# A change to a kernel

A Trainium2 kernel in raw Bass. Each change is traced through the code before it is run; then its result is given, and at the end why.

## The inputs

From the reference program:

~~~python
D_MODEL = 1024
BATCH = 1
SEQ = 256
DEPTH = 2
N_MEM = 256
EPS = 1e-6
NEG_INF = -1e30
Q_BLOCK = 128
DIFF_HEADS = 8
DIFF_QK_DIM = 64
DIFF_V_DIM = 2 * DIFF_QK_DIM
DIFF_QK_WIDTH = 2 * DIFF_HEADS * DIFF_QK_DIM
DIFF_WIDTH = DIFF_HEADS * DIFF_V_DIM
DIL_GROUPS = ((128, 1), (512, 4), (2048, 16))
N_DIL_GROUPS = len(DIL_GROUPS)
DIL_HEADS = 4
DIL_HEAD_DIM = 128
DIL_WIDTH = DIL_HEADS * DIL_HEAD_DIM
DIL_QKV_WIDTH = N_DIL_GROUPS * DIL_WIDTH
MEM_HEADS = 4
MEM_HEAD_DIM = 128
MEM_WIDTH = MEM_HEADS * MEM_HEAD_DIM
N_BRANCH = 3
REL_BUCKETS = 32
REL_MAX_DIST = 1024
N_BIAS_HEADS = DIFF_HEADS + N_DIL_GROUPS * DIL_HEADS
IN_SIZES = (DIFF_QK_WIDTH, DIFF_QK_WIDTH, DIFF_WIDTH, DIFF_WIDTH,
            DIL_QKV_WIDTH, DIL_QKV_WIDTH, DIL_QKV_WIDTH, DIL_WIDTH,
            MEM_WIDTH, MEM_WIDTH, N_BRANCH * D_MODEL)
N_IN = sum(IN_SIZES)
DEPTH_2 = 4
N_MIXERS = 3
HEAD_DIM = 64
RMS_EPS = 1e-6
SWA_Q_HEADS = D_MODEL // HEAD_DIM
SWA_KV_HEADS = SWA_Q_HEADS // 4
def setup_inputs(seed=0):
    out = dict(first_inputs(seed))
    for name, value in second_inputs(seed + 1).items():
        if name != "x":
            out[name + "_2"] = value
    return out
def setup_inputs(seed=0):
    import zlib
    import numpy as np
    out = dict(_drawn_inputs(seed))
    spreads = {}
    factors = {'g_norm': 3.313,
     'g_mem': 8.0,
     'swa_sinks_2': 8.0,
     'gla_b_gate_2': 5.036,
     'gla_head_norm_2': 5.271}
    for name, (base, spread) in spreads.items():
        noise = np.random.default_rng([zlib.crc32(name.encode()), seed]).standard_normal(out[name].shape)
        drawn = base * np.exp(spread * noise) if base else spread * noise
        out[name] = __import__('jax').numpy.asarray(drawn.astype(out[name].dtype))
    for name, factor in factors.items():
        out[name] = (out[name] * factor).astype(out[name].dtype)
    return out
~~~

## The kernel

This version passes the check below. Parts that the changes do not touch are left out, as marked.

~~~python
import math
from contextlib import ExitStack
import numpy as np
import concourse.bass as bass
from concourse import mybir
F32 = mybir.dt.float32
F32R = mybir.dt.float32r
ALU = mybir.AluOpType
ACT = mybir.ActivationFunctionType
AXX = mybir.AxisListType.X
P = 128
D = 1024
# ... lines 13 to 15 left out
EPS = 1e-6
# ... lines 17 to 20 left out
NSPL = 7
# ... lines 22 to 76 left out
    up = (j[:, None] <= j[None, :]).astype(np.float32)
# ... lines 78 to 88 left out
    def up(self, event, by=1):
        name = event[0]
        self.n[name] = self.n.get(name, 0) + by
        if self.real:
            assert self.value[event] == self.n[name], event
        else:
            assert event not in self.value, event
            self.value[event] = self.n[name]
        return self.handle(name), by
    def at(self, event):
        if self.real:
            return self.handle(event[0]), self.value[event]
        return self.handle(event[0]), 0
class Engine:
    def __init__(self, e):
        self.e, self.met = e, {}
    def wait_ge(self, sem, value):
        if self.e is not None and self.met.get(id(sem), 0) < value:
            self.met[id(sem)] = value
            self.e.wait_ge(sem, value)
    def then_inc(self, sem, by):
        return self
# ... lines 111 to 114 left out
    def activation(self, out, a, func, bias=0.0, scale=1.0, accum=None):
        return self.e.activation(out, a, func, bias=bias, scale=scale, accum_out=accum) if self.e else self
    def tensor_copy(self, out, a):
        return self.e.tensor_copy(out, a) if self.e else self
    def tensor_tensor(self, out, a, b, op):
        return self.e.tensor_tensor(out, a, b, op) if self.e else self
    def tensor_scalar(self, out, a, s1, s2, op0, op1=None):
        if not self.e:
            return self
        return self.e.tensor_scalar(out, a, s1, None, op0) if op1 is None else self.e.tensor_scalar(out, a, s1, s2, op0, op1)
    def scalar_tensor_tensor(self, out, a, s, b, op0, op1):
        return self.e.scalar_tensor_tensor(out=out, in0=a, scalar=s, in1=b, op0=op0, op1=op1) if self.e else self
    def tensor_reduce(self, out, a, op, negate=False):
        return self.e.tensor_reduce(out, a, AXX, op, negate=negate) if self.e else self
    def reciprocal(self, out, a):
        return self.e.reciprocal(out, a) if self.e else self
# ... lines 131 to 136 left out
        self.ps, self.S, self.W = ps, S, W
# ... lines 138 to 141 left out
        self.ps, self.S, self.W = s.ps[:, k, :], s.S[:, 520 * k:520 * k + 514], s.W[:, 768 * k:768 * k + 512]
# ... lines 143 to 145 left out
        self.hi, self.lo = hi, lo
        self.tok = [[[], []] for _ in range(8)]
        self.tok_hi = [[[], []] for _ in range(8)]
        self.free = [[] for _ in range(8)]
# ... lines 150 to 160 left out
        self.A, self.b0 = A, b0
        self.hi, self.lo = A.hi[:, b0:8, :], A.lo[:, b0:8, :]
# ... lines 163 to 182 left out
        self.i, self.r, self.ld, self.n, self.ada, self.ends, self.land = i, r, ld, n, ada, None, 0
class Memory:
    def __init__(self, nc, ctx, I, C, out):
        def sb(name, shape, dt=F32):
            return ctx.enter_context(nc.sbuf_tensor(name, shape, dt))
        self.I, self.C, self.out = I, C, out
        self.raw = sb("raw", [P, NRAW, 2, 512])
        self.whi = sb("whi", [P, NSPL, 2, 512], F32R)
        self.wlo = sb("wlo", [P, NSPL, 2, 512], F32R)
        self.X = sb("X", [P, 2, D])
# ... lines 193 to 209 left out
        self.S = [sb(f"S{j}", [P, 1040]) for j in range(2)]
        self.W = [sb(f"W{j}", [P, 1536]) for j in range(2)]
        self.GB = [ctx.enter_context(nc.psum_tensor(f"G{i}", [P, 512], F32)) for i in range(4)]
        self.AB = [ctx.enter_context(nc.psum_tensor(f"A{i}", [P, 2, 512], F32)) for i in range(2)]
        self.kvs = nc.dram_tensor("kv_scratch", (2, P, D), F32, kind="Internal").ap()
        self.mrows = nc.dram_tensor("mod_rows", (4, 64, P), F32, kind="Internal").ap()
        self.scratch = nc.dram_tensor("bias_scratch", (20, 64, 512), F32, kind="Internal").ap()
def cseg(w, r0, nk, segs):
    res, at = [], 0
    for c0, n in segs:
# ... lines 220 to 292 left out
def turning(key):
    name, last = key[0], key[-1]
# ... lines 295 to 320 left out
class Order:
    def __init__(self, M, tally, eng):
        self.M, self.e, self.at, self.up = M, Engine(eng), tally.at, tally.up
        self.HT, self.OT = TA(M.HTh, M.HTl), TA(M.OTh, M.OTl)
# ... lines 325 to 328 left out
        self.pfree, self.pbusy = [[] for _ in range(NB)], [False] * NB
        self.smn, self.nid = 0, 0
        self.pend, self.live, self.place, self.age = [], [None] * 2, list(self.slots), 0
        self.stream = weight_stream(M.I)
        self.piece, self.half, self.halves, self.adaq, self.held, self.steps = 0, 0, [], [], 0, 0
        self.raw_free, self.todo, self.freed, self.landed = [[] for _ in range(NRAW)], [], [-9] * NRAW, -9
        self.spl_free = [[] for _ in range(NSPL)]
        self.acc = None
        self.modq, self.mod_ev, self.deferred, self.scr, self.step = [], {}, [], [], None
        self.bias_free, self.bias_at = [[] for _ in range(6)], list(range(6))
        self.w16_free = []
        self.mkvb = []
        self.later, self.rests, self.early, self.soon, self.seats = [], [], None, [], False
        self.seat, self.clk, self.loose = None, {"PE": 0, "DVE": 0, "ACT": 0}, []
        self.afree, self.aheld, self.bclk = [[] for _ in range(4)], [False] * 4, [0] * 8
    def h_none(self, *a):
        pass
    h_load = h_memset = h_piece = h_split = h_rest = h_ada = h_ada_tr = h_ada_sum = h_ada_mod = h_mm = h_mm1 = h_none
# ... lines 347 to 353 stand in the diff
        return sem, self.nid
    def gbank(self):
        if self.seats:
            g = min((self.bclk[g], self.gage[g], g) for g in range(4) if not self.gheld[g])[2]
            self.gage[g], self.bclk[g] = max(self.gage) + 1, max(self.bclk[g], self.clk["PE"]) + 0.7
            return g
# ... lines 360 to 362 left out
    def smc(self, n):
        if self.smn % SM + n > SM:
            self.smn += SM - self.smn % SM
        a = self.smn % SM
        self.smn += n
        return self.M.sm[:, a:a + n]
    def blk(self, n):
        return Blk(self, n)
    def mk_blk(self, n):
        def fits():
            return any(not any(self.pbusy[k:k + n]) for k in range(NB - n + 1)) and (
                self.pbusy.count(False) >= n + 2 or not self.busy())
        if self.seats and self.busy() and not fits():
            self.advance(lambda: fits() or not self.busy())
        return Blk(self, n)
    def busy(self):
        return bool(self.pend) or bool(self.loose) or any(x is not None for x in self.live)
    def spend(self, engine, us, ready=0):
# ... lines 381 to 406 left out
    def advance(self, done=None):
        while done is None or not done():
# ... lines 409 to 444 left out
            at, _, engine, us, bank, u = min(can, key=lambda x: x[:2])
# ... lines 446 to 460 left out
    def heads(self, name, t, bias=False, **kw):
# ... lines 462 to 464 left out
        for kc in range(w):
# ... lines 466 to 551 left out
        p.ends = self.spend("ACT", 1.05, p.land)
# ... lines 553 to 560 left out
        done = ("ve_ada", p.ada)
# ... lines 562 to 575 left out
        for k, (_, n, _) in enumerate(self.halves):
# ... lines 577 to 601 left out
    def take(self, key, ahead=True):
        if ahead:
            self.refill()
        elif not self.halves:
            self.refill(1)
        k, n, lo = self.halves.pop(0)
        assert k == key, (k, key)
        for p in [p for p in self.todo if p.ada is None and p.n == n]:
            self.put(p)
        self.held += 1
        self.steps += 1
        return n, lo
    def give(self, n, used):
        self.held -= 1
        self.spl_free[n % NSPL] = [used]
    def ada_sums(self, age=6, least=1):
        while self.adaq and self.steps - self.adaq[0][4] >= age and self.gheld.count(False) > least:
            l, u, b, acc, _ = self.adaq.pop(0)
# ... lines 620 to 623 left out
            tot, added = self.smc(4), ("ac_ada", (l, u))
# ... lines 625 to 638 left out
        tr, have = self.new("pe_tr"), self.new("ac_tr")
# ... lines 640 to 649 left out
        b.tok = [self.load("POOL", f"mr{l}_{c}", b.a, src.unsqueeze(0).to_broadcast([P, D]), b.w + [self.mod_ev[l]])]
# ... lines 651 to 657 left out
        for _ in range(2):
# ... lines 659 to 700 left out
        done = self.new("ve_ev")
        self.spend("DVE", 0.7, self.spend("ACT", 0.62, self.clk["PE"]))
        self.h_silu(blk.a[:, g * 512:g * 512 + 512], ps[:, :], full, blk.w, self.new("ac_ev"), done)
        blk.tok = blk.tok + [done]
        return [done]
    def load(self, queue, name, dst, src, waits=()):
# ... lines 707 to 709 left out
    def mean(self, t, N):
        q, done = self.smc(1), self.new("ve_n")
        self.h_mean(q, N.n4[:, 2 * t:2 * t + 1], N.n4[:, 2 * t + 1:2 * t + 2], N.sq[t], done)
        return q, done
    def rstd(self, q, have, r=None):
        r = self.smc(1) if r is None else r
        done = self.new("po_r")
        self.h_pow(q, r, have, done)
        return r, done
    def square(self, N, t, u, src, ready, tmp):
        done = self.new("ac_sq")
# ... lines 721 to 726 left out
        c, done = slice(u * 512, u * 512 + 512), self.new("ve_n")
        self.h_xa(N.row[t].a[:, c], src, N.A.a[:, c], ready, N.A.tok + N.row[t].w, done)
        N.row[t].tok = N.row[t].tok + [done]
    def row_gain(self, name, src, queue="POOL"):
        b = self.mk_blk(4)
        b.tok = [self.load(queue, name, b.a, src.unsqueeze(0).to_broadcast([P, D]), b.w)]
        return b
    def rstd_of(self, ss, n, mult, ready):
        ms, r = self.smc(n), self.smc(n)
        mean, done = self.new("ve_n"), self.new("po_r")
# ... lines 737 to 739 left out
        g, tr = self.gbank(), self.new("pe_tr")
        self.h_tr(g, src, ready, self.gfree[g], tr)
        return g, tr
    def affine(self, t, c, g, tr, scol, bcol, ctok, hn=False):
        tmp, have = self.mk_blk(2), self.new("ac_tr" if c else "ve_tr")
# ... lines 745 to 747 left out
    def split_tr(self, t, c, g, dst, tmp, have, const=1.0):
        hi, lo = self.new("ac_tr"), self.new("ve_tr")
# ... lines 750 to 757 left out
    def to_T(self, src, ready, dst, scol=None, bcol=None, const=1.0, ctok=(), nk=8, hn=False):
# ... lines 759 to 791 left out
    def normed(self, N, factor=None):
# ... lines 793 to 822 left out
    def setup(self):
        M, I, C = self.M, self.M.I, self.M.C
# ... lines 825 to 907 left out
        for r, _ in u["bias"]:
# ... lines 909 to 1056 left out
        done = [self.new("ve_n"), self.new("ve_n")]
# ... lines 1058 to 1062 left out
        M, I, memb, b0, d0, self.trmem = self.M, self.M.I, self.memb, self.mk_blk(8), [], []
# ... lines 1064 to 1076 left out
        self.xtok = [[self.tx], [self.tx]]
# ... lines 1078 to 1083 left out
        N, d1 = Norm(self, self.gn), [None, None]
# ... lines 1085 to 1118 left out
    def layer1(self, l):
        M, I = self.M, self.M.I
        HT, OT, gemm = self.HT, self.OT, self.gemm
# ... lines 1122 to 1179 left out
        for hf in range(2):
            vb = self.mk_blk(4)
            gemm(HT, 0, ("diff", l, hf, 2), D, "TT", self.ev_copy(vb))
            gb = self.mk_blk(4)
# ... lines 1184 to 1198 left out
        def gate_of(i, u):
            gb = self.mk_blk(4)
# ... lines 1201 to 1208 left out
        def y_of(key, b0, K, u, gb, first):
            last = []
            def ev(g, ps, full):
# ... lines 1212 to 1216 left out
                added = None if first else self.new("ve_ev" if end else "po_ev")
# ... lines 1218 to 1226 left out
        for u in range(2):
            gb = gate_of(2, u)
# ... lines 1229 to 1231 left out
        for u in range(2):
            gb = gate_of(1, u)
# ... lines 1234 to 1239 left out
        N = Norm(self, self.row_gain("gn1", I["g_norm"][1]) if l == 0 else None)
        def resid(u):
            def ev(t, ps, full):
                read = self.residual(None, u, t, ps[:, :], full, N, l == 0 and u * t == 1)
# ... lines 1244 to 1257 left out
        last = self.apart(HT, ("wo", l, 1), resid(1))
# ... lines 1259 to 1262 left out
        gb = self.row_gain("gf", I["g_final"])
        N2 = self.modulated(0, 0)
        xg, by_gain = [self.mk_blk(4) for _ in range(2)], [[], []]
# ... lines 1266 to 1273 left out
        def both_norms(t):
            m, have = self.mean(t, N)
            q, sums, total = self.smc(2), self.new("ve_n"), self.new("ve_n")
            self.h_mean2(q, m, N2.n4[:, 2 * t:2 * t + 1], N2.n4[:, 2 * t + 1:2 * t + 2], N2.sq[t], have, sums, total)
            r2 = self.rstd(q[:, 1:2], total)
            r1[t] = self.rstd(m, have)
# ... lines 1280 to 1282 left out
        def make(t):
            part = then(t)
            r, tr = r1[t]
            for u in range(2):
                c, done = slice(u * 512, u * 512 + 512), self.new("ve_n")
                self.h_by(M.X[:, t, c], xg[t].a[:, c], r, [tr] + by_gain[t], done)
                self.xtok[t] = self.xtok[t] + [done]
            xg[t].release(self.xtok[t])
# ... lines 1291 to 1303 stand in the diff
        xs = self.M.X[:, t, u * 512:u * 512 + 512]
        if gb is None:
            self.h_addx(xs, ps, full, list(self.xtok[t]), added)
            read = added
        else:
            self.h_resid(xs, tmp, ps, gb.a[:, u * 512:u * 512 + 512], full, gb.tok, list(self.xtok[t]), read, added)
        N.nx[t].append(added)
        def sums():
            self.square(N, t, u, xs, added, tmp)
            if N.B is not None:
                self.times_gain(N, t, u, xs, added)
# ... lines 1315 to 1318 left out
        return [read]
    def swa_head(self, l):
        M, j = self.M, l // 3
# ... lines 1322 to 1327 left out
        def rope_bank(ps, t, blk, c0, nh, full):
            tmp = self.blk(2)
            read, done = self.new("ve_ev"), self.new("po_ev")
# ... lines 1331 to 1340 left out
        def ev_kv(t, ps, full):
            read, done = rope_bank(ps, t, kvb, t * 512, 4, full)
# ... lines 1343 to 1349 left out
    def sit(self, pairs, spare, three=True, slack=0.1):
# ... lines 1351 to 1365 left out
    def swa_layer(self, l):
# ... lines 1367 to 1374 left out
        for u in range(2):
# ... lines 1376 to 1379 left out
            def ev_q(t, ps, full, u=u, qt=qt, q=q, qT=qT):
                at = self.spend("DVE", 1.5, self.clk["PE"]) + 1.5
                read, done = rope_bank(ps, t, qt[t], 0, 8, full)
# ... lines 1383 to 1407 left out
        lo = self.new("ve_ev")
# ... lines 1409 to 1413 left out
        g, full = self.gbank(), self.new("pe_nar")
# ... lines 1415 to 1420 left out
    def gla_layer(self, l):
        M, V, R, st = self.M, [self.glaV, None], [None, None], {"n": [0, 0]}
# ... lines 1423 to 1427 left out
        aT, wg, bgt, tmp = self.mk_blk(1), self.mk_blk(2), self.mk_blk(2), self.mk_blk(4)
        tw = self.load("POOL", "wgu", wg.a[0:16, :], M.I["gla_w_gate_up_2"][0], wg.w)
        tb = self.load("POOL", "bgt", bgt.a, M.I["gla_b_gate_2"].to_broadcast([P, 512]), bgt.w)
        g, full = self.narrow()
        F = {"g": g, "full": full, "aT": aT, "wg": wg, "tw": tw, "bgt": bgt, "tb": tb, "la": la, "tmp": tmp}
        self.h_glaz(0, F)
        self.gfree[g] = [("ve_gla", 0)]
        def gate():
# ... lines 1436 to 1453 left out
        for h in range(4):
# ... lines 1455 to 1462 left out
            give = [keep[-1].release] if h > 1 else []
# ... lines 1464 to 1483 left out
        def end():
            self.rise()
            last = [x for t in range(2) for x in self.OT.tok[7][t]]
# ... lines 1487 to 1495 left out
        M, vb, st = self.M, [self.foxv, None], {"t": [], "n": [0, 0]}
# ... lines 1497 to 1500 left out
        g, full = self.narrow()
        F = {"g": g, "full": full, "zt": zt, "fb": fb, "tbf": tbf, "z8": z8, "cum": cb.a, "tcm": tcm}
# ... lines 1503 to 1518 left out
        done = []
# ... lines 1520 to 1553 left out
    def out_proj(self, l, end):
# ... lines 1555 to 1574 left out
        gb = self.mod_row(l, 16)
        N = self.modulated(l, 1)
        ws = {}
# ... lines 1578 to 1598 left out
        last = ([part(0, u, h) for u in range(2) for h in range(2)], [part(1, 0, 0)],
# ... lines 1600 to 1612 left out
    def ffn(self, l):
        M, OT = self.M, self.OT
# ... lines 1615 to 1634 left out
        for v in range(1, 11):
# ... lines 1636 to 1638 left out
            def ev(g, ps, full):
# ... lines 1640 to 1644 left out
                self.h_gu(1, ps[:, :], full, tmp, None, keep["g"], u, (b0, OT.waits(b0, 2)), hi, lo, v == 10)
# ... lines 1646 to 1650 left out
            if v == 6:
                gb = self.mod_row(l, 40)
# ... lines 1653 to 1663 left out
            if v == 8:
                N = self.modulated(l + 1, 0) if l < 3 else Norm(self, self.row_gain("fn", M.I["final_norm_2"]))
            if v < 10:
                down(v - 1)
        ws = {}
        def part(t, v, ns, late=False):
            def f():
# ... lines 1671 to 1680 left out
                def resid():
                    fr = self.residual(gb, ns[0], t, M.AB[t][:, ns[0], :], done, N, t == 1 and not late and l < 3)
                    self.slots[t].ps_free = fr if ns[0] == 0 else self.slots[t].ps_free + fr
                    if t and ns[0]:
                        gb.release(N.nx[0] + N.nx[1])
# ... lines 1686 to 1689 left out
            return f
        last = ([part(0, 8, (0, 1)), part(0, 9, (0, 1)), part(0, 10, (0,)), part(0, 10, (1,))],
                [part(1, 8, (0, 1)), part(1, 9, (0, 1))], [part(1, 10, (0,)), part(1, 10, (1,), l < 3)])
        if l < 3:
            head = (self.swa_head, self.gla_head, self.fox_head)[(l + 1) % 3](l + 1)
            self.turn(last, self.normed(N), head)
            return None
# ... lines 1697 to 1705 stand in the diff
    def run(self):
        M = self.M
        self.setup()
        for l in range(2):
            self.layer1(l)
        for l in range(4):
# ... lines 1712 to 1715 left out
        self.h_end(stored, self.scr)
class Apart:
    def __init__(self, o, A, key, evac):
        self.o, self.A, self.key, self.evac, self.steps, self.ns, self.g, self.ahead = o, A, key, evac, 4, [], None, True
# ... lines 1720 to 1730 left out
        n, lo = self.ns[i]
        done = (("pe_first", "pe_w")[t], n)
# ... lines 1733 to 1753 left out
        self.tok = []
    def release(self, toks):
        for j in range(self.k, self.k + self.n):
            self.o.pbusy[j] = False
            self.o.pfree[j] = list(toks)
class Norm:
    def __init__(self, o, A, B=None):
        self.n4, self.A, self.B, self.nx, self.sq, self.row = o.smc(4), A, B, [[], []], [[], []], [None, None]
# ... lines 1762 to 1764 left out
        self.S, self.W = a[:, 0:1024], a[:, 1024:2304]
        self.S_free = self.W_free = [x for r in o.bias_free for x in r]
class TensorE(Order):
    def three(self, o, a, w, start, stop):
        self.e.matmul(o, a[0], w[0], start, False)
        self.e.matmul(o, a[0], w[1], False, False)
        return self.e.matmul(o, a[1], w[0], False, stop)
    def h_mm(self, A, kb, s, lo, modes, gs, start, end, free, used, first):
        e, M = self.e, self.M
# ... lines 1774 to 1811 left out
        e, M = self.e, self.M
# ... lines 1813 to 1826 left out
    def h_ada_tr(self, g, b, acc, free, summed):
        e, M = self.e, self.M
        for t in free:
            e.wait_ge(*self.at(t))
        e.wait_ge(*self.at(acc))
# ... lines 1832 to 1836 left out
        e, M = self.e, self.M
# ... lines 1838 to 1843 left out
        e, M = self.e, self.M
# ... lines 1845 to 1850 left out
        e, M = self.e, self.M
# ... lines 1852 to 1859 left out
        e, M = self.e, self.M
# ... lines 1861 to 1867 left out
        e, M = self.e, self.M
# ... lines 1869 to 1872 left out
        e, M = self.e, self.M
# ... lines 1874 to 1877 left out
        e, M = self.e, self.M
# ... lines 1879 to 1886 left out
        e, M = self.e, self.M
# ... lines 1888 to 1894 left out
        e, M, HT = self.e, self.M, self.HT
# ... lines 1896 to 1899 left out
        for kc in range(8):
# ... lines 1901 to 1905 left out
        e, M = self.e, self.M
# ... lines 1907 to 1922 left out
        e, M = self.e, self.M
# ... lines 1924 to 1928 left out
    def h_down(self, b, s, lo, free, start, used):
        e, M, OT = self.e, self.M, self.OT
# ... lines 1931 to 1933 left out
        for t in range(2):
            a = (OT.hi[:, b, t * P:t * P + P], OT.lo[:, b, t * P:t * P + P])
            for n in range(2):
                mm = self.three(M.AB[t][:, n, :], a, (M.whi[:, s, n, :], M.wlo[:, s, n, :]), start, False)
        mm.then_inc(*self.up(used))
    def h_down1(self, t, ns, b, s, lo, end, done):
        e, M, OT = self.e, self.M, self.OT
        e.wait_ge(*self.at(lo))
        for x in OT.tok[b][t]:
            e.wait_ge(*self.at(x))
        a = (OT.hi[:, b, t * P:t * P + P], OT.lo[:, b, t * P:t * P + P])
# ... lines 1945 to 1950 stand in the diff
            b = u["b"]["lg", 0]
            lg = M.AB[b // 2 - 2]
            for x in u["q"].tok + u["k"].tok + self.bank_free(b) + self.bank_free(b + 1):
                e.wait_ge(*self.at(x))
            for t in range(2):
                for m in range(2):
                    c = j * 256 + t * P
# ... lines 1958 to 1981 left out
        e, M, sl, h, B = self.e, self.M, u["sl"], u["h"], u["B"]
# ... lines 1983 to 2008 left out
    def h_dil(self, u, what, kc):
        e, M, sl, hh, B = self.e, self.M, u["sl"], u["h"], u["B"]
        j = hh % 2
        W = sl.W[:, :].rearrange("p (n q) -> p n q", n=6)
# ... lines 2013 to 2040 left out
        e, M, sl, t = self.e, self.M, u["sl"], u["t"]
# ... lines 2042 to 2089 left out
        e, M, sl, h, t = self.e, self.M, u["sl"], u["h"], u["t"]
# ... lines 2091 to 2123 left out
        ps = self.bank_ps(b)
# ... lines 2125 to 2127 left out
class ScalarE(Order):
    def h_split(self, s, src, ld, free, hi):
# ... lines 2130 to 2133 left out
        e.activation(self.M.whi[:, s], src, ACT.Copy).then_inc(*self.up(hi))
    def h_copy(self, out, ps, full, free, done):
# ... lines 2136 to 2139 left out
        e.activation(out, ps, ACT.Copy).then_inc(*self.up(done))
    def h_silu(self, out, ps, full, free, tanh, done):
# ... lines 2142 to 2145 left out
        e.activation(out, ps, ACT.Tanh, scale=0.5).then_inc(*self.up(tanh))
    def h_tanh(self, out, ps, full, free, done):
# ... lines 2148 to 2151 left out
        e.activation(out, ps, ACT.Tanh, scale=0.5).then_inc(*self.up(done))
    def h_square(self, tmp, xs, added, out, done):
        e = self.e
        e.wait_ge(*self.at(added))
        for t in tmp.w:
            e.wait_ge(*self.at(t))
        e.activation(tmp.a, xs, ACT.Square, scale=1.0 / 32, accum=out).then_inc(*self.up(done))
    def h_cols(self, g, g2, vr, ab, ready, trs, tcols, tadb, th, tanh, tc8):
        e = self.e
        e.wait_ge(*self.at(tcols))
        e.activation(th, self.M.cols[:, COL["c"]:COL["c"] + 8], ACT.Tanh, scale=0.5).then_inc(*self.up(tanh))
# ... lines 2163 to 2166 left out
    def h_affine(self, g, tmp, c, hn, scol, bcol, tr, ctok, done):
# ... lines 2168 to 2172 left out
        for i in range(4):
            kc = i % 2 if hn else 4 * c + i
            a = e.activation(tmp.a[:, i * P:i * P + P], self.M.GB[g][:, i * P:i * P + P], ACT.Identity,
                             bias=0.0 if bcol is None else bcol[:, kc:kc + 1], scale=scol[:, kc:kc + 1])
        a.then_inc(*self.up(done))
    def h_split_tr(self, hi_ap, lo_ap, src, const, have, free, hi, lo):
# ... lines 2179 to 2182 left out
        e.activation(hi_ap, src, ACT.Copy, scale=1.0 if const is None else const).then_inc(*self.up(hi))
    def h_mod_T(self, g, b, l, free, ready, tr, have):
# ... lines 2185 to 2188 left out
        e.activation(b.a[0:64, 0:P], self.M.GB[g][0:64, 0:P], ACT.Copy).then_inc(*self.up(have))
    def h_kvT(self, g, t, kvb, ready, kT, free, tr, done):
# ... lines 2191 to 2193 left out
        e.activation(kT.a.rearrange("p (n c) -> p n c", n=4)[:, :, t * P:t * P + P],
                     self.M.GB[g][:, :].rearrange("p (n c) -> p n c", n=4), ACT.Copy).then_inc(*self.up(done))
    def h_qT(self, g, t, qt, ready, qT, free, tr, done):
        self.h_kvT(g, t, qt, ready, qT, free, tr, done)
    def h_w16(self, src, tl, hi, lo, prev):
# ... lines 2199 to 2202 left out
        e.activation(self.M.w16h, src, ACT.Copy).then_inc(*self.up(hi))
    def h_sel(self, b, tsel, done):
        self.e.wait_ge(*self.at(tsel))
        self.e.activation(self.M.sel[:, :], b.a[:, 0:16], ACT.Copy).then_inc(*self.up(done))
    def soft_log(self, tmp, ready, key):
        e = self.e
        e.wait_ge(*self.at(ready))
        e.activation(tmp, tmp, ACT.Exp, scale=-1.0).then_inc(*self.up(("ac_log", (key, 0))))
        e.wait_ge(*self.at(("ac_log", (key, 0))))
        e.activation(tmp, tmp, ACT.Ln, bias=1.0).then_inc(*self.up(("ac_log", (key, 1))))
# ... lines 2213 to 2216 left out
    def h_foxz(self, i, F):
        e, M = self.e, self.M
        if i == 1:
            self.soft_log(F["fb"].a[:, 64:96], ("ve_log", "fox"), "fox")
        elif i == 3:
            for t in [("pe_fox", 3)] + self.w16_free:
                e.wait_ge(*self.at(t))
            e.activation(M.w16[:, :], M.GB[F["g"]][:, 0:256], ACT.Copy).then_inc(*self.up(("ac_fox", 3)))
        elif i == 4:
            e.wait_ge(*self.at(("ve_fox", 4)))
            e.activation(M.w16[64:128, :], F["zt"].a[64:128, :], ACT.Copy).then_inc(*self.up(("ac_fox", 4)))
    def h_gu0(self, ps, tmp, act, full, free, tanh, gated, u):
# ... lines 2229 to 2232 left out
        e.activation(tmp.a[:, 0:256], ps[:, 0:256], ACT.Tanh, scale=0.5).then_inc(*self.up(tanh))
    def h_gu(self, part, ps, full, tmp, tanh, gated, u, dst, hi, lo, end):
        e, OT = self.e, self.OT
        if part == 0:
            e.wait_ge(*self.at(full))
            for t in tmp.w:
                e.wait_ge(*self.at(t))
            e.activation(tmp.a[:, 0:512], ps, ACT.Tanh, scale=0.5).then_inc(*self.up(tanh))
            return
        b0, free = dst
        e.wait_ge(*self.at(u))
        for t in free:
# ... lines 2245 to 2250 stand in the diff
            S4 = sl.S[:, 0:1024].rearrange("p (n k) -> p n k", n=4)
            e.wait_ge(*self.at(u.ev("ve", "max")))
            for n in range(4):
                ex = e.activation(S4[:, n, :], S4[:, n, :], ACT.Exp, bias=u["nm"][:, n:n + 1], accum=u["su"][:, n:n + 1])
            ex.then_inc(*self.up(u.ev("ac", "e")))
        elif what == "cp":
            for x in [u.ev("pe", "tr")] + sl.W_free:
                e.wait_ge(*self.at(x))
            e.activation(sl.W[:, 0:512], self.bank_ps(u["b"]["tr", 0]), ACT.Copy).then_inc(*self.up(u.ev("ac", "w")))
        elif what == "sq":
            e.wait_ge(*self.at(u.ev("pe", "pv")))
            for t in range(2):
                sq = e.activation(sl.W[:, 1024 + t * P:1024 + t * P + P], self.bank_ps(u["b"]["pv", 0])[:, t * P:t * P + P],
                                  ACT.Square, accum=u["ss"][:, t:t + 1])
            sq.then_inc(*self.up(u.ev("ac", "sq")))
    def h_mem(self, u, what):
        e, sl, h = self.e, u["sl"], u["h"]
        if what == "exp":
# ... lines 2269 to 2272 left out
            for t in range(2):
                ex = e.activation(S[:, t, :], p2[:, t, :], ACT.Exp, bias=u["nm2"][:, t:t + 1], scale=128 ** -0.5,
                                  accum=u["su"][:, t:t + 1])
            ex.then_inc(*self.up(u.ev("ac", "e")))
        elif what == "cp":
            for x in [u.ev("pe", "tr")] + sl.W_free:
                e.wait_ge(*self.at(x))
            e.activation(sl.W[:, 0:512], self.bank_ps(u["b"]["tr", 0]), ACT.Copy).then_inc(*self.up(u.ev("ac", "w")))
        elif what == "hi":
            self.round_head(u, h)
    def round_head(self, u, b):
# ... lines 2284 to 2286 left out
        e.activation(self.OT.hi[:, b, :], u["tmp"].a, ACT.Copy).then_inc(*self.up(u.ev("ac", "hi")))
    def h_dil(self, u, what, kc):
        e, sl = self.e, u["sl"]
        if what == "exp":
            e.wait_ge(*self.at(u.ev("ve", f"max{kc}")))
            e.activation(sl.S[:, 0:768], sl.S[:, 0:768], ACT.Exp, bias=u["nm"],
                         accum=u["su"]).then_inc(*self.up(u.ev("ac", f"e{kc}")))
        elif what == "cp":
# ... lines 2295 to 2298 left out
            W = sl.W[:, :].rearrange("p (n q) -> p n q", n=6)
            ps = self.bank_ps(u["b"]["tr", kc])[:, 0:(n1 - n0) * P].rearrange("p (n q) -> p n q", q=P)
            e.activation(W[:, n0:n1, t * P:t * P + P], ps, ACT.Copy).then_inc(*self.up(u.ev("ac", f"w{kc}")))
        elif what == "hi":
            self.round_head(u, 4 + u["h"])
    def h_ada_sum(self, g, b, summed, added, tot):
# ... lines 2305 to 2309 left out
        op.then_inc(*self.up(added))
    def h_identr(self, tid, done):
        self.e.wait_ge(*self.at(tid))
        self.e.activation(self.M.identr[:, :], self.M.ident[:, :], ACT.Copy).then_inc(*self.up(done))
    def h_mask(self, msk, tms, tmr, snk, neg, tsk, tng):
        if tmr[1] == 0:
            self.e.wait_ge(*self.at(tms))
            self.e.activation(self.M.maskr[:, :], msk, ACT.Copy).then_inc(*self.up(tmr))
    def h_four(self, u, what, kc):
        e, M, sl, t = self.e, self.M, u["sl"], u["t"]
        K = (t + 1) * P
        if what == "exp":
# ... lines 2322 to 2324 left out
            for i in range(4):
                ex = e.activation(sl.S[:, i * K:i * K + K], lg[:, i // 2, i % 2 * K:i % 2 * K + K], ACT.Exp,
                                  bias=u["nm"][:, i:i + 1], scale=0.125, accum=u["su"][:, i:i + 1])
# ... lines 2328 to 2330 left out
        elif what == "cp":
            for x in [u.ev("pe", f"tr{kc}")] + (sl.W_free if kc == 0 else []):
                e.wait_ge(*self.at(x))
            e.activation(sl.W[:, kc * 512:kc * 512 + 512], self.bank_ps(u["b"]["tr", kc]),
                         ACT.Copy).then_inc(*self.up(u.ev("ac", f"cp{kc}")))
    def h_bring(self, u, what):
# ... lines 2337 to 2340 left out
        if what == "cp":
            for x in [u.ev("pe", "tr")] + u["to"].w:
                e.wait_ge(*self.at(x))
            e.activation(u["to"].a.rearrange("p (n c) -> p n c", n=4)[:, :, t * P:t * P + P], src,
                         ACT.Copy).then_inc(*self.up(u.ev("ac", "cp")))
        else:
# ... lines 2347 to 2349 left out
            if u["scol"] is None:
                e.activation(ot, src, ACT.Copy).then_inc(*self.up(u.ev("ac", "hi")))
# ... lines 2352 to 2357 left out
    def h_gla(self, u, what):
# ... lines 2359 to 2364 left out
        elif what == "xc":
# ... lines 2366 to 2368 left out
            e.activation(u["hb"][3], self.bank_ps(u["b"]["x", 0])[:, 0:P], ACT.Copy,
                         scale=128 ** -0.5).then_inc(*self.up(u.ev("ac", "xc")))
    def h_fin(self, u, what):
# ... lines 2372 to 2375 left out
        for t in range(2):
            sq = e.activation(u["own"][:, t * 256:t * 256 + 256], self.bank_ps(u["b"]["pv", 0])[:, t * 256:t * 256 + 256], ACT.Square,
                              accum=u["ss"][:, t:t + 1])
        sq.then_inc(*self.up(u.ev("ac", "sq")))
class VectorE(Order):
# ... lines 2381 to 2384 left out
    def h_rest(self, s, src, hi, lo):
        e, M = self.e, self.M
        e.wait_ge(*self.at(hi))
        e.tensor_tensor(M.wlo[:, s], src, M.whi[:, s].bitcast(F32), ALU.subtract).then_inc(*self.up(lo))
# ... lines 2389 to 2405 left out
        e, M = self.e, self.M
# ... lines 2407 to 2448 left out
    def h_rows(self, out, src, r, other, op, waits, done):
        e = self.e
        for t in waits:
            e.wait_ge(*self.at(t))
        e.scalar_tensor_tensor(out, src, r, other, ALU.mult, op).then_inc(*self.up(done))
# ... lines 2454 to 2458 left out
        e, M = self.e, self.M
# ... lines 2460 to 2483 left out
        e, M = self.e, self.M
# ... lines 2485 to 2492 left out
        e, M = self.e, self.M
# ... lines 2494 to 2510 left out
    def h_addx(self, xs, ps, full, ready, added):
# ... lines 2512 to 2515 left out
        e.tensor_tensor(xs, ps, xs, ALU.add).then_inc(*self.up(added))
    def h_resid(self, xs, tmp, ps, gate, full, gtok, ready, gated, added):
# ... lines 2518 to 2521 left out
        e.tensor_tensor(tmp.a, ps, gate, ALU.mult).then_inc(*self.up(gated))
# ... lines 2523 to 2525 left out
        e.tensor_tensor(xs, xs, tmp.a, ALU.add).then_inc(*self.up(added))
    def h_amod(self, l, summed, done):
        e, M = self.e, self.M
# ... lines 2529 to 2535 left out
    def h_rope(self, ps, t, dst, nh, tmp, cb, full, trp, free, read, done):
# ... lines 2537 to 2548 left out
        e.tensor_tensor(m, x[:, :, ::-1, :], s, ALU.mult).then_inc(*self.up(read))
    def h_w16(self, src, tl, hi, lo, prev):
        e, M = self.e, self.M
# ... lines 2552 to 2559 left out
        e, M, la, tmp = self.e, self.M, F["la"], F["tmp"]
# ... lines 2561 to 2581 left out
        e, M = self.e, self.M
# ... lines 2583 to 2622 left out
    def h_gu(self, part, ps, full, tmp, tanh, gated, u, dst, hi, lo, end):
# ... lines 2624 to 2631 left out
        for t in tmp.w:
            e.wait_ge(*self.at(t))
        e.scalar_tensor_tensor(up, g, 0.5, ps, ALU.mult, ALU.mult).then_inc(*self.up(u))
        if end:
            b0 = dst[0]
            e.wait_ge(*self.at(hi))
# ... lines 2638 to 2643 stand in the diff
        if what == "max":
            (r, tb), lg = u["bias"][0], M.AB[u["b"]["lg", 0] // 2 - 2]
            for x in [u.ev("pe", "lg"), tb] + sl.S_free:
                e.wait_ge(*self.at(x))
            for t in range(2):
                bt = M.bias_t[:, r, 128 - 128 * t:384 - 128 * t].unsqueeze(1).to_broadcast([P, 2, 256])
# ... lines 2650 to 2654 left out
        elif what == "w":
            rc, r1 = u["rc"], u["r1"]
            e.wait_ge(*self.at(u.ev("ac", "e")))
            e.reciprocal(rc, u["su"]).then_inc(*self.up(self.link(u, 0)))
# ... lines 2659 to 2667 left out
        elif what == "oc":
            e.wait_ge(*self.at(u.ev("ac", "sq")))
# ... lines 2670 to 2684 left out
    def h_mem(self, u, what):
# ... lines 2686 to 2692 left out
        elif what == "w":
            S = sl.S[:, 0:512].rearrange("p (t k) -> p t k", t=2)
            e.wait_ge(*self.at(u.ev("ac", "e")))
            e.reciprocal(u["rc"], u["su"]).then_inc(*self.up(self.link(u, 1)))
# ... lines 2697 to 2704 left out
    def gated(self, u, gate, gtok):
# ... lines 2706 to 2708 left out
        e.tensor_tensor(tmp.a, self.bank_ps(u["b"]["pv", 0])[:, 0:256], gate, ALU.mult).then_inc(*self.up(u.ev("ve", "o")))
# ... lines 2710 to 2714 left out
    def h_dil(self, u, what, kc):
        e, M, sl, hh, B = self.e, self.M, u["sl"], u["h"], u["B"]
        if what == "max":
# ... lines 2718 to 2722 left out
            for gi in range(3):
                r, tb = u["bias"][gi]
                e.wait_ge(*self.at(tb))
# ... lines 2726 to 2730 left out
        elif what == "w":
            e.wait_ge(*self.at(u.ev("ac", f"e{kc}")))
            e.reciprocal(u["rc"], u["su"]).then_inc(*self.up(self.link(u, kc)))
# ... lines 2734 to 2743 left out
    def h_four(self, u, what, kc):
# ... lines 2745 to 2760 left out
        elif what == "norm":
# ... lines 2762 to 2765 left out
            e.reciprocal(u["rc"], u["su"]).then_inc(*self.up(self.link(u, 3)))
# ... lines 2767 to 2832 left out
class GpSimdE(Order):
# ... lines 2834 to 2865 left out
    def h_gu(self, part, ps, full, tmp, tanh, gated, u, dst, hi, lo, end):
# ... lines 2867 to 2874 left out
class SyncE(Order):
# ... lines 2876 to 2881 left out
    def h_piece(self, r, segs, i, free):
        for t in free:
            self.e.wait_ge(*self.at(t))
        for n, (at, width, src) in enumerate(segs):
            dst = self.M.raw[:, r].rearrange("p c n -> p (c n)") if at == "dn" else self.M.raw[:, r, :, at:at + width]
            self.e.dma_start(dst, src).then_inc(*self.up((f"raw{r}", (i, n)), 16))
    def h_end(self, stored, scr):
# ... lines 2889 to 2928 left out
~~~

## The check

Each version is built for the chip and then run in the instruction-level simulator with its race detector on. The run must end, and the outputs must be finite and agree with the reference within bounds. A version can fail by a data race, a semaphore race, a deadlock, NaN or inf, wrong values, a read of memory that it has not written, or a refusal by the build. The simulator fills memory that was never written with NaN and refuses most reads of bytes that still belong to an earlier tile. The race detector takes semaphore waits and drains, with what follows from them, as order. Queue order serves between TensorE's matmuls and transposes, except in the row-tile case below; on another engine it does not order a compute instruction's write after an earlier compute instruction's read, whatever the distance. It also counts as data races, when nothing orders them, two engines on one PSUM bank and 32-partition quadrant, reads included; two matmuls from different row tiles of one tiling mode into one bank and quadrant; and two Pool instructions in which different Q7 cores both read or both write the same 16 partitions, the cores being counted from each operand's start partition. A wait on an engine's compute instruction covers its earlier compute instructions. Most reads of SBUF or PSUM bytes last written under another tensor's name are refused, padding included.

## Change 1, to the kernel above

~~~diff
--- before.py
+++ after.py
@@ -347,7 +347,7 @@
     h_copy = h_silu = h_tanh = h_gate = h_square = h_rstd = h_mean = h_pow = h_rows = h_none
     h_tr = h_affine = h_split_tr = h_cols = h_lam = h_btab = h_bias = h_addx = h_resid = h_none
     h_mod_T = h_spread = h_mean2 = h_by = h_xa = h_gu0 = h_gu0_tr = h_amod = h_narrow = h_rope = h_kvT = h_none
-    h_gu = h_down = h_down1 = h_end = h_none
+    h_gu = h_down = h_down1 = h_down2 = h_last_part = h_last_bias = h_last_rows = h_end = h_none
     h_diff = h_mem = h_dil = h_four = h_bring = h_w16 = h_sel = h_foxz = h_gla = h_mask = h_identr = h_fin = h_glaz = h_none
     def new(self, sem):
         self.nid += 1
@@ -1291,13 +1291,28 @@
             return part
         self.turn(last.both(), make, head)
         gb.release(by_gain[1])
-    def final_norm(self, t, N, gb, dst):
-        r, tr = self.rstd(*self.mean(t, N))
-        ends = [self.new("ve_n"), self.new("ve_n")]
-        for u in range(2):
-            self.h_rows(dst(u), self.M.X[:, t, u * 512:u * 512 + 512], r, gb.a[:, u * 512:u * 512 + 512], ALU.mult,
-                        [tr] + N.nx[t] + N.sq[t] + gb.tok, ends[u])
-        return ends
+    def last_part(self, t, i, c0, n, gb, gain, yb, full, F):
+        tmp = self.mk_blk(2)
+        ps, xs = self.M.AB[t][:, c0 // 512, c0 % 512:c0 % 512 + n], self.M.X[:, t, c0:c0 + n]
+        read, added, sq, xg = self.new("ve_ev"), self.new("ve_ev"), self.new("ac_sq"), self.new("ve_n")
+        scratch = tmp.a[:, 0:n]
+        self.h_last_part(scratch, xs, ps, gb.a[:, c0:c0 + n], gain.a[:, c0:c0 + n], yb.a[:, t * D + c0:t * D + c0 + n],
+                         F["s"][:, i:i + 1], full, gb.tok, gain.tok, tmp.w + yb.w, list(self.xtok[t]), read, added, sq, xg)
+        F["tmp"].append((tmp, sq))
+        F["sq"].append(sq)
+        F["xg"].append(xg)
+        return [read]
+    def last_bias(self, F):
+        F["tb"] = self.new("ve_n")
+        self.h_last_bias(F["b"], F["s"], F["sq"][0], F["tb"])
+    def last_rows(self, t, yb, F):
+        root, hi, lo = self.new("ac_sq"), self.new("ac_ev"), self.new("ve_n")
+        n = len(F["sq"]) - 1
+        self.h_last_rows(yb.a[:, t * D:t * D + 512], yb.a[:, t * D + 512:t * D + D], F["s"][:, n:n + 1], F["b"], F["w"],
+                         F["sq"][-1], F["tb"], F["xg"][-1], root, [self.new("ve_n") for _ in range(5)], hi, lo)
+        for tmp, sq in F["tmp"]:
+            tmp.release([sq])
+        return hi, lo
     def residual(self, gb, u, t, ps, full, N, late=False):
         tmp = self.mk_blk(2)
         read, added = self.new("ve_ev"), self.new("ve_ev")
@@ -1697,9 +1712,24 @@
         yb = self.mk_blk(8)
         stored = []
         for t in range(2):
-            for f in last[0] if t == 0 else last[1] + last[2]:
+            F = dict(s=self.smc(4), b=self.smc(1), w=self.smc(6), tmp=[], sq=[], xg=[])
+            cuts = [(0, 512), (512, 512)]
+            for f in (last[0] if t == 0 else last[1])[:2]:
                 f()
-            for u, d in enumerate(self.final_norm(t, N, N.A, lambda u: yb.a[:, t * D + u * 512:t * D + u * 512 + 512])):
+            for i, (c0, n) in enumerate(cuts):
+                if i == len(cuts) - 1:
+                    self.last_bias(F)
+                for kc in range(2):
+                    if (10, kc) not in ws:
+                        ws[(10, kc)] = self.take(("dn", l, 10))
+                    s, lo = ws[(10, kc)]
+                    done = ("pe_dn", (l, t, 10, c0, kc))
+                    self.h_down2(t, c0, n, 4 + kc, s % NSPL, lo, done)
+                    if t == 1 and i == 1:
+                        self.give(s, done)
+                        OT.free[4 + kc] = [done]
+                self.last_part(t, i, c0, n, gb, N.A, yb, done, F)
+            for u, d in enumerate(self.last_rows(t, yb, F)):
                 stored.append(self.load("SP", f"out{t}{u}", M.out[0][t * P:t * P + P, u * 512:u * 512 + 512],
                                         yb.a[:, t * D + u * 512:t * D + u * 512 + 512], [d]))
         return stored
@@ -1945,6 +1975,15 @@
         for n in ns:
             mm = self.three(M.AB[t][:, n, :], a, (M.whi[:, s, n, :], M.wlo[:, s, n, :]), False, end)
         mm.then_inc(*self.up(done))
+    def h_down2(self, t, c0, n, b, s, lo, done):
+        e, M, OT = self.e, self.M, self.OT
+        e.wait_ge(*self.at(lo))
+        for x in OT.tok[b][t]:
+            e.wait_ge(*self.at(x))
+        a = (OT.hi[:, b, t * P:t * P + P], OT.lo[:, b, t * P:t * P + P])
+        k, c = c0 // 512, c0 % 512
+        mm = self.three(M.AB[t][:, k, c:c + n], a, (M.whi[:, s, k, c:c + n], M.wlo[:, s, k, c:c + n]), False, b % 2 == 1)
+        mm.then_inc(*self.up(done))
     def h_diff(self, u, what):
         e, M, sl, j = self.e, self.M, u["sl"], u["h"] % 4
         if what == "lg":
@@ -2245,6 +2284,18 @@
             e.wait_ge(*self.at(t))
         e.activation(OT.hi[:, b0:b0 + 2, :].rearrange("p a c -> p (a c)"), tmp.a[:, 512:1024],
                      ACT.Copy).then_inc(*self.up(hi))
+    def h_last_part(self, tmp, xs, ps, gate, gain, y, acc, full, gtok, ntok, free, ready, read, added, sq, xg):
+        e = self.e
+        e.wait_ge(*self.at(added))
+        e.activation(tmp, xs, ACT.Square, scale=1.0 / 32, accum=acc).then_inc(*self.up(sq))
+    def h_last_rows(self, y0, y1, s, b, w, sq, tb, xg, root, steps, hi, lo):
+        e = self.e
+        e.wait_ge(*self.at(sq))
+        e.wait_ge(*self.at(tb))
+        e.activation(w[:, 0:1], s, ACT.Sqrt, bias=b, scale=1.0).then_inc(*self.up(root))
+        e.wait_ge(*self.at(xg))
+        e.wait_ge(*self.at(steps[4]))
+        e.activation(y0, y0, ACT.Copy, scale=w[:, 5:6]).then_inc(*self.up(hi))
     def h_diff(self, u, what):
         e, sl = self.e, u["sl"]
         if what == "exp":
@@ -2638,6 +2689,41 @@
             e.tensor_tensor(OT.lo[:, b0:b0 + 2, :].rearrange("p a c -> p (a c)"), up,
                             OT.hi[:, b0:b0 + 2, :].rearrange("p a c -> p (a c)").bitcast(F32),
                             ALU.subtract).then_inc(*self.up(lo))
+    def h_last_part(self, tmp, xs, ps, gate, gain, y, acc, full, gtok, ntok, free, ready, read, added, sq, xg):
+        e = self.e
+        e.wait_ge(*self.at(full))
+        for x in gtok + free:
+            e.wait_ge(*self.at(x))
+        e.tensor_tensor(tmp, ps, gate, ALU.mult).then_inc(*self.up(read))
+        e.wait_ge(*self.at(read))
+        for x in ready:
+            e.wait_ge(*self.at(x))
+        e.tensor_tensor(xs, xs, tmp, ALU.add).then_inc(*self.up(added))
+        e.wait_ge(*self.at(added))
+        for x in ntok:
+            e.wait_ge(*self.at(x))
+        e.tensor_tensor(y, xs, gain, ALU.mult).then_inc(*self.up(xg))
+    def h_last_bias(self, b, s, sq, done):
+        e = self.e
+        e.wait_ge(*self.at(sq))
+        e.tensor_scalar(b, s[:, 0:1], EPS, None, ALU.add).then_inc(*self.up(done))
+    def h_last_rows(self, y0, y1, s, b, w, sq, tb, xg, root, steps, hi, lo):
+        e = self.e
+        e.wait_ge(*self.at(sq))
+        e.wait_ge(*self.at(tb))
+        e.tensor_scalar(w[:, 1:2], s, b, None, ALU.add).then_inc(*self.up(steps[0]))
+        e.wait_ge(*self.at(root))
+        e.reciprocal(w[:, 2:3], w[:, 0:1]).then_inc(*self.up(steps[1]))
+        e.wait_ge(*self.at(steps[0]))
+        e.wait_ge(*self.at(steps[1]))
+        e.scalar_tensor_tensor(w[:, 3:4], w[:, 2:3], w[:, 1:2], w[:, 2:3], ALU.mult, ALU.mult).then_inc(*self.up(steps[2]))
+        e.wait_ge(*self.at(steps[2]))
+        e.tensor_scalar(w[:, 4:5], w[:, 3:4], -0.5, 1.5, ALU.mult, ALU.add).then_inc(*self.up(steps[3]))
+        e.wait_ge(*self.at(steps[3]))
+        e.tensor_tensor(w[:, 5:6], w[:, 2:3], w[:, 4:5], ALU.mult).then_inc(*self.up(steps[4]))
+        e.wait_ge(*self.at(xg))
+        e.wait_ge(*self.at(steps[4]))
+        e.tensor_scalar(y1, y1, w[:, 5:6], None, ALU.mult).then_inc(*self.up(lo))
     def h_diff(self, u, what):
         e, M, sl, l, j = self.e, self.M, u["sl"], u["l"], u["h"] % 4
         S = sl.S[:, 0:1024].rearrange("p (m t k) -> p m t k", t=2, m=2)
~~~

### Trace

1. Hunks in order.
 - The no-op list gains `h_down2`, `h_last_part`, `h_last_bias`, `h_last_rows`.
 - `final_norm` goes; `last_part`, `last_bias`, `last_rows` come, using 2-unit blocks, `M.sm` columns, `yb`, and semaphores `ve_ev`, `ac_sq`, `ve_n`, `ac_ev`.
 - The tail of `ffn` for the last layer now runs two parts per t, then v = 10 by hand with cuts (0,512) and (512,512), OT blocks 4 and 5, and `pe_dn`.
 - TensorE gains `h_down2`, writing `AB[t][:, k, c:c+n]`.
 - ScalarE gains Square with accumulator, Sqrt and a scaled Copy.
 - VectorE gains gate, add, gain, the bias column, a five-step refinement and the scaling of `y1`.

2. Signatures and dispatch. The `h_last_part` call passes scratch, xs, ps, gate, gain, y, acc, full, gb.tok, gain.tok, tmp.w+yb.w, xtok, read, added, sq, xg: 16 values against 16 parameters. `h_last_rows` gets y0, y1, s, b, w, sq, tb, xg, root, five steps, hi, lo: 12 against 12. `h_down2` gets 7 for 7. Engines without a method fall to `h_none`. Closed.

3. Event counts. Is every awaited event incremented, and each name by one engine? VectorE increments read, added (`ve_ev`), xg, tb, steps, lo (`ve_n`). ScalarE increments sq, root (`ac_sq`) and hi (`ac_ev`). TensorE increments `pe_dn`, with labels (l,t,10,c0,kc): eight distinct ones. The labels used by `part` stand in left-out lines, but its v = 10 parts are no longer called in the last layer. Values are assigned in issue order by `up`, so the order of `new` is immaterial.

4. Which parts run? `last[0][:2]` is part(0,8) and part(0,9); `last[1][:2]` is part(1,8) and part(1,9). The v = 10 parts, with their residual, are replaced. Are any products lost or doubled? Each (t, c0) gets kc 0 and 1, blocks 4 and 5, from slots `s % NSPL`. For c0 = 0, k = 0; for c0 = 512, k = 1, c = 0, width 512. That covers both output halves once. That v = 10 lives in blocks 4 and 5 rests on a left-out assignment of b0; v = 8, 9, 10 rotating in pairs of blocks is consistent with it.

5. Weight slots. At t = 0, i = 0 the `take(("dn", l, 10))` happens twice, kc 0 then 1, after v = 8 and 9. Later trips find the key in `ws`. Held splits: at most 6 if v = 8, 9, 10 have two each, under NSPL = 7. `take` returns n, `give(s, done)` takes that n, called at t = 1, i = 1 for each kc with that kc's last reader. TensorE waits `lo`, whose VectorE producer waited `hi`, so both splits are there.

6. PSUM accumulation. `three(..., False, b % 2 == 1)` starts nothing and stops at kc = 1. The Trainium skill's PSUM page says a matmul without `first_mm` adds where the bit is set; the v = 0 start set those bits over both banks, and no new start clears them. `last_mm` has no effect on the bits, so stopping one bank before the other is harmless.

7. Bank conflict? At t = 0, i = 0 VectorE reads AB[0] bank half 0 after `full`, the kc = 1 event. TensorE meanwhile writes AB[0] half 1: another 2 KiB bank. It then goes to AB[1] for t = 1, different banks again. No later matmul returns to half 0. ScalarE's new instructions use only SBUF. Closed by `e.wait_ge(*self.at(full))` and `c0 // 512`.

8. Scratch, `xs` and `y`, i = 0. VectorE waits `full`, gate tokens, `tmp.w + yb.w`, writes scratch, waits read, waits `xtok`, adds into xs, waits added, multiplies by gain into y. ScalarE waits added before it overwrites scratch; `added` finishes the last VectorE read of scratch. ScalarE's Square and VectorE's gain product both only read xs. Could y be written by VectorE over live bytes of an older owner? `yb.w` stands in the wait loop. Could the gain row be unloaded? `ntok` is waited. Closed.

9. Block space. Scratch blocks are held until `last_rows`: 2 × 2 units per t, beside yb 8, gb 4 and N.A 4, about 20 units. NB is left out. The end of `layer1` holds a gain row of 4, xg 4 + 4 and the modulated N2 rows in addition, so such a sum is plausible already; fragmentation cannot be formed. At t = 1 the reused scratch carries `[sq]`, and sq is the last access to it.

10. The bias column. Before i = 1, `last_bias` makes VectorE wait the i = 0 Square and write b = s[0] + EPS. Does this cycle? That Square waits only on added from i = 0, already issued earlier on VectorE. No cycle. TensorE's i = 1 products wait for nothing of it.

11. Which sum does `last_rows` read? `n = len(F["sq"]) - 1 = 1`, so s = column 1; s + b = s0 + s1 + EPS. Scale 1/32 squared gives 1/1024, the mean over D. Both columns of the mean are included once. Columns 2 and 3 of the 4 are never read, so no NaN fill is met.

12. Refinement by hand. w0 = sqrt(m); w1 = m; w2 = 1/w0; w3 = w2·m·w2; w4 = 1.5 − 0.5·w3; w5 = w2·w4. This is one Newton step for 1/sqrt(m). The skill's ScalarE page gives Sqrt a loose budget but a measured 58 ULP; the step squares that error away. m is at least EPS, so no division by zero.

13. Same-engine reads. The VectorE page warns that DRAIN does not make a read after write safe. Step 1 waits sq and tb; step 2 waits root; step 3 waits steps 0 and 1; step 4 waits 2; step 5 waits 3; the final waits 4. ScalarE waits sq and tb before Sqrt, and steps[4] before Copy. Every column is written once.

14. y0 and y1. ScalarE rescales y0 in place after `xg` of i = 1, which covers the earlier i = 0 product; VectorE rescales y1 after the same event. The halves are disjoint. Each output DMA waits its own event: u = 0 on hi, u = 1 on lo, as `enumerate` pairs them. gain times x times w5 equals the old product up to rounding.

15. Operand legality. Sqrt with a [P,1] bias and Copy with a [P,1] scale: the ScalarE page allows scale and bias as immediates or per-partition pointers; Copy's bias remains 0.0. `tensor_scalar` with a column scalar and one op goes through the wrapper's `None` form. All dtypes are F32 here except the matmul splits, already F32R.

16. The sm ring. `last_part` and `last_rows` draw 4 + 1 + 6 columns per t; `smc` skips a run that would cross the end. The 22 columns are small, and SM is left out. The writers stand behind the whole down projection and its gate waits, so earlier attention readers of reused columns are far behind in the wait chain. An exact wrap cannot be computed.

17. Weighing. No fault was found. Residual doubts are NB fragmentation, the ring wrap, and a left-out caller of `final_norm`. The riskiest new access is ScalarE's overwrite of scratch straight after VectorE used it, closed by `e.wait_ge(*self.at(added))` in ScalarE's `h_last_part`. The forecast is a pass.

Verdict before the run: it passes the check (chance of passing: 86 in 100).

### Result

The version passed the check.

## Why change 1 passed

A near version failed with a data race:

~~~text
PsumBankConflict: PSUM bank conflict (core 0): DVE READ(A1) and the earlier PE WRITE(A1) both use PSUM bank 7, partitions 0-31, and nothing orders them: the earlier instruction is PE instruction #13006 and engine DVE is only synchronized with PE instructions through #13000.
Prior Instruction I-14598 :  PE Matmult out=[dt.float32@A1_set+768:[[1024, 128], [1, 256]]] in=[dt.float32r@whi_set+2816:[[7168, 128], [1, 256]], dt.float32r@OTl_set+1408:[[2048, 128], [1, 128]]] start_tensor_calc=False stop_tensor_calc=True tile_size=(128, 128) tile_position=(0, 0)  update:S[s_pe_dn]++1
[cut]
~~~

From that version to this one:

~~~diff
--- before.py
+++ after.py
@@ -1305,5 +1305,5 @@
     def last_bias(self, F):
         F["tb"] = self.new("ve_n")
-        self.h_last_bias(F["b"], F["s"], len(F["sq"]), F["sq"][-1], F["tb"])
+        self.h_last_bias(F["b"], F["s"], F["sq"][0], F["tb"])
     def last_rows(self, t, yb, F):
         root, hi, lo = self.new("ac_sq"), self.new("ac_ev"), self.new("ve_n")
@@ -1714,5 +1714,5 @@
         for t in range(2):
             F = dict(s=self.smc(4), b=self.smc(1), w=self.smc(6), tmp=[], sq=[], xg=[])
-            cuts = [(0, 512), (512, 512)] if t == 0 else [(0, 512), (512, 256), (768, 256)]
+            cuts = [(0, 512), (512, 512)]
             for f in (last[0] if t == 0 else last[1])[:2]:
                 f()
@@ -1726,5 +1726,5 @@
                     done = ("pe_dn", (l, t, 10, c0, kc))
                     self.h_down2(t, c0, n, 4 + kc, s % NSPL, lo, done)
-                    if t == 1 and i == 2:
+                    if t == 1 and i == 1:
                         self.give(s, done)
                         OT.free[4 + kc] = [done]
@@ -2704,8 +2704,8 @@
             e.wait_ge(*self.at(x))
         e.tensor_tensor(y, xs, gain, ALU.mult).then_inc(*self.up(xg))
-    def h_last_bias(self, b, s, n, sq, done):
+    def h_last_bias(self, b, s, sq, done):
         e = self.e
         e.wait_ge(*self.at(sq))
-        e.tensor_scalar(b, s[:, 0:1], s[:, 1:2] if n == 2 else 0.0, EPS, ALU.add, ALU.add).then_inc(*self.up(done))
+        e.tensor_scalar(b, s[:, 0:1], EPS, None, ALU.add).then_inc(*self.up(done))
     def h_last_rows(self, y0, y1, s, b, w, sq, tb, xg, root, steps, hi, lo):
         e = self.e
~~~

The place most easily broken is VectorE reading a PSUM bank in `h_last_part` while TensorE runs on. Of TensorE's down products its gate product waits only for `full`, the kc = 1 event of its own cut, and nothing makes TensorE wait for that read. TensorE's next `h_down2` calls are therefore unordered against it. What keeps this right is `cuts = [(0, 512), (512, 512)]`: with `c0 // 512` each cut is one whole bank, so the next cut lands in the other bank, or in `AB[1]`, and no later matmul returns to a bank being read.

The near version cut t = 1 as (0, 512), (512, 256), (768, 256). The last two share the upper bank of A1, bank 7. The message's write is `A1_set+768`, 256 wide, with `OTl_set+1408` (5·256 + 128: block 5, t = 1) and stop set: the final product of cut (768, 256), kc = 1. VectorE is synchronized only through #13000, and #13006 is six matmuls later, which fits two `three` calls. The message does not print the reader's operands, but the code leaves the gate product of cut (512, 256): the one of cut (0, 512) reads the lower bank, and the one of cut (768, 256) waits for #13006 itself.

The rule is that two engines may not be on one bank and 32-partition quadrant unordered, disjoint columns included. It stands in the check and the message, and in the Trainium skill's PSUM page, where it is a hardware error. The near version on a chip: not run.

The trace in hindsight. The forecast was right. Step 7 decided it: it placed the gate read and the following matmuls in different banks and closed on `full` and `c0 // 512`. One detail is false: step 16 says that `last_part` and `last_rows` draw the `sm` columns, but the line `F = dict(s=self.smc(4), b=self.smc(1), w=self.smc(6), tmp=[], sq=[], xg=[])` in `ffn` draws them; its count of 22 stands. Step 17 ranked the ScalarE overwrite of scratch as the riskiest access; the near version shows the bank cut of step 7 was the tighter spot. The pass settles for the simulator the doubts on block space (step 9), the `sm` ring (step 16) and a left-out caller of `final_norm` (step 17). Steps 4, 5, 9 and 16 leaned on left-out lines or plausibility: where v = 10 sits, the splits held, NB and SM.

To carry over. When a PSUM result is evacuated in column pieces while TensorE goes on to write the next pieces without waiting for the reader, check that each piece ends on a 2 KiB bank boundary, or that the reader has waited for TensorE's last write to that bank, since disjoint columns of one bank still conflict.
